# A change to a kernel

A Trainium2 kernel in Tile. Each change is traced through the code before it is run; then its result is given, and at the end why.

## The inputs

From the reference program:

~~~python
D_MODEL = 1024
BATCH = 1
SEQ = 512
DEPTH = 1
HEAD_DIM = 64
N_HEADS_A = 8
N_KV_A = 2
N_HEADS_B = 8
N_KV_B = 2
WIDTH_A = N_HEADS_A * HEAD_DIM
WIDTH_B = N_HEADS_B * HEAD_DIM
MIX_WIDTH = WIDTH_A + WIDTH_B
Q_BLOCK = 128
WINDOW = 128
GRID_W = 64
ROPE_THETA = 10000.0
EPS = 1e-6
D_FF = ((8 * D_MODEL + 3 * 256 - 1) // (3 * 256)) * 256
IN_COLS = (N_HEADS_A + 2 * N_KV_A + N_HEADS_B + 2 * N_KV_B) * HEAD_DIM
SPLITS = tuple(int(s) for s in np.cumsum([WIDTH_A, N_KV_A * HEAD_DIM, N_KV_A * HEAD_DIM,
                                           WIDTH_B, N_KV_B * HEAD_DIM])[:])
PLE_DIM = 256
D_POOL = D_MODEL // 2
POOL_WINDOWS = (2, 4, 8, 16)
N_POOL_GROUPS = len(POOL_WINDOWS)
POOL_GROUP_DIM = D_POOL // N_POOL_GROUPS
SB_HEADS = 8
SB_HEAD_DIM = 64
D_SB = SB_HEADS * SB_HEAD_DIM
D_FF_2 = ((8 * D_MODEL // 3 + 255) // 256) * 256
D_IN = D_POOL + 3 * D_SB + 2 * D_MODEL
RMS_EPS = 1e-6
_drawn_inputs = setup_inputs
def setup_inputs(seed=0):
    out = dict(first_inputs(seed))
    for name, value in second_inputs(seed + 1).items():
        if name != "x":
            out[name + "_2"] = value
    return out
def setup_inputs(seed=0):
    import zlib
    import numpy as np
    out = dict(_drawn_inputs(seed))
    spreads = {}
    factors = {'sink_b': 8.0,
     'norm_mix_2': 7.882,
     'pool_scale_2': 8.0,
     'norm_ffn_2': 19.236,
     'norm_ple_2': 64.0,
     'norm_final_2': 7.431,
     'p_2': 3.765,
     'w_ple_gate_2': 5.641,
     'w_ple_proj_2': 3.772}
    for name, (base, spread) in spreads.items():
        noise = np.random.default_rng([zlib.crc32(name.encode()), seed]).standard_normal(out[name].shape)
        drawn = base * np.exp(spread * noise) if base else spread * noise
        out[name] = __import__('jax').numpy.asarray(drawn.astype(out[name].dtype))
    for name, factor in factors.items():
        out[name] = (out[name] * factor).astype(out[name].dtype)
    return out
~~~

## The kernel

This version passes the check below. Parts that the changes do not touch are left out, as marked.

~~~python
from contextlib import ExitStack
import concourse.bass as bass
import concourse.tile as tile
from concourse import mybir
from concourse._compat import with_exitstack
from concourse.masks import make_identity
F32 = mybir.dt.float32
F32R = mybir.dt.float32r
BF16 = mybir.dt.bfloat16
I32 = mybir.dt.int32
AF = mybir.ActivationFunctionType
ALU = mybir.AluOpType
AX = mybir.AxisListType
PSUM = bass.MemoryType.PSUM
P = 128
S = 512
D = 1024
NT = S // P
NK = D // P
EPS = 1e-6
NEG = -1.0e38
U_BUFS = 21
PRIO_A = 500
PRIO_B = 100
PRIO_S = 500
PRIO_T = 300
PRIO_N = 300
NFIRST = 4
PRIO_O = 300
@with_exitstack
def transformer_pair(ctx: ExitStack, tc: tile.TileContext, A: dict, out: bass.AP, spill: dict):
    nc = tc.nc
    const = ctx.enter_context(tc.tile_pool(name="const", bufs=1))
    rawp = ctx.enter_context(tc.tile_pool(name="rawp", bufs=2))
    up = ctx.enter_context(tc.tile_pool(name="up", bufs=U_BUFS))
    sm = ctx.enter_context(tc.tile_pool(name="sm", bufs=6))
    wt1 = ctx.enter_context(tc.tile_pool(name="wt1", bufs=4))
    BANKS = dict(acc=3, f=2, av=1, tp=2)
    ps_pool = {k: ctx.enter_context(tc.tile_pool(name="ps_" + k, bufs=b, space=PSUM)) for k, b in BANKS.items()}
    block1 = ExitStack()
    xp, rowp = [block1.enter_context(tc.tile_pool(name=n, bufs=b, side="right", reuse_waits="tile"))
                for n, b in (("xp", NT), ("rowp", 2))]
    pl = {}
    phase_stack = [ExitStack()]
    def phase(**bufs):
        phase_stack[0].close()
        phase_stack[0] = ExitStack()
        pl.clear()
        pl["lo"] = nc.vector
        for k, b in bufs.items():
            pl[k] = phase_stack[0].enter_context(
                tc.tile_pool(name=nm(k), bufs=b, reuse_waits="tile"))
        pl["wts"] = [wt1] * 4 + [pl["wt"]] * bufs["wt"] if "wt" in pl else [wt1]
        cnt[2] = -1
    cnt = [0, 0, 0, 0]
    loads = []
    def nm(s):
        cnt[0] += 1
        return f"{s}_{cnt[0]}"
    def u_tile(shape, dt=F32):
        return up.tile(shape, dt, tag="u", name=nm("u"))
    def t_tile(shape, dt=F32):
        return pl["t"].tile(shape, dt, tag="t", name=nm("t"))
    def p_tile(shape, dt=F32):
        return pl["p"].tile(shape, dt, tag="p", name=nm("p"))
    def s_tile(n, tag, dt=F32, bufs=6):
        return sm.tile([P, n], dt, tag=tag, name=nm(tag), bufs=bufs)
    def ps_tile(tag):
        return ps_pool[tag].tile([P, 512], F32, tag=tag, name=nm(tag))
    def acc_tile():
        return ps_tile("acc")
    def any_tile():
        cnt[3] += 1
        return ps_tile(("acc", "f", "acc", "f", "acc", "av")[cnt[3] % 6])
    def tp_tile():
        return ps_tile("tp")
    def av_tile():
        return ps_tile("av")
    def const_in(name, shape, pool=None):
        t = (pool or const).tile(shape, F32, name=nm("c_" + name))
        nc.sync.dma_start(out=t, in_=A[name])
        return t
    def row_in(name):
        t = pl.get("row", rowp).tile([P, D], F32, tag="row", name=nm("row"))
        nc.sync.dma_start(out=t, in_=A[name].partition_broadcast(P))
        return t
    def queue_after(later, earlier):
        tc.add_manual_dep(later.ins, earlier.ins.name,
                          mybir.DependencyInfo(mybir.DependencyClass.NoSync, mybir.DependencyReason.DATA),
                          reason="order")
    def load_w(dram, n=1024, parts=1):
        raw = rawp.tile([P, 1024], F32, tag="raw", name=nm("raw"))
        pools = pl["wts"]
        cnt[2] += 1
        w = pools[cnt[2] % len(pools)].tile([P, 2, 1024], F32R, tag="wt", name=nm("wt"))
        for i in range(parts):
            c = slice(i * n // parts, (i + 1) * n // parts)
            loads.append(nc.sync.dma_start(out=raw[:, c], in_=dram[:, c] if parts > 1 else dram))
            nc.scalar.activation(w[:, 0, c], raw[:, c], AF.Copy)
            pl["lo"].tensor_tensor(w[:, 1, c], raw[:, c], w[:, 0, c].bitcast(F32), op=ALU.subtract)
        return w
    def mm3(ps, st, mv, first, last):
        nc.tensor.matmul(ps, lhsT=st[0], rhs=mv[0], start=first, stop=False)
        nc.tensor.matmul(ps, lhsT=st[0], rhs=mv[1], start=False, stop=False)
        nc.tensor.matmul(ps, lhsT=st[1], rhs=mv[0], start=False, stop=last)
    def rsqrt(ms, n, out_t=None, eps=EPS):
        a = s_tile(n, f"rs_a{n}")
        i = s_tile(n, f"rs_i{n}", I32)
        y = out_t if out_t is not None else s_tile(n, f"rs_y{n}")
        t = s_tile(n, f"rs_t{n}")
        nc.vector.tensor_scalar(a, ms, eps, 0.5, op0=ALU.add, op1=ALU.mult)
        nc.vector.tensor_scalar(i, a.bitcast(I32), 1, None, op0=ALU.logical_shift_right)
        nc.vector.tensor_scalar(
            y.bitcast(I32), i, -1.0, float(0x5F3759DF - (1 << 22) - (1 << 31)),
            op0=ALU.mult, op1=ALU.add)
        for _ in range(3):
            if n == 1:
                nc.vector.scalar_tensor_tensor(t, y, a[:, 0:1], y, op0=ALU.mult, op1=ALU.mult)
            else:
                nc.vector.tensor_tensor(t, y, y, op=ALU.mult)
                nc.vector.tensor_tensor(t, t, a, op=ALU.mult)
            nc.vector.scalar_tensor_tensor(y, t, 1.5, y, op0=ALU.subtract, op1=ALU.mult)
        return y
    def mean_square(x_ap):
        junk = (p_tile if "p" in pl else t_tile)([P, D], BF16)
        ms = s_tile(1, "ms")
        nc.scalar.activation(junk, x_ap, AF.Square, scale=1.0 / 32.0, accum_out=ms)
        return ms
    def transpose_tile(h_t, hT, tt):
        for kq in range(2):
            pt = tp_tile()
            for j in range(4):
                k = kq * 4 + j
                nc.tensor.transpose(pt[:, j * P:(j + 1) * P], h_t[:, k * P:(k + 1) * P], ident)
            split_many([(pt[:, j * P:(j + 1) * P], hT[kq * 4 + j][:, 0, tt * P:(tt + 1) * P],
                         hT[kq * 4 + j][:, 1, tt * P:(tt + 1) * P]) for j in range(4)])
    pending = []
    def flush():
        while pending:
            transpose_tile(*pending.pop(0))
    def new_hT():
        return [u_tile([P, 2, S], F32R) for _ in range(NK)]
    def tok(t, c0, c1):
        return (t[:, 0, c0:c1], t[:, 1, c0:c1])
    def wcols(w, c0, c1):
        return (w[:, 0, c0:c1], w[:, 1, c0:c1])
    def t_mm(ps, w, off, hT, c0, c1):
        n = len(hT)
        for k in range(n):
            mm3(ps[:, :c1 - c0], wcols(w, off + k * P, off + (k + 1) * P), tok(hT[k], c0, c1),
                k == 0, k == n - 1)
    def n_mm(ps, aT, ws, tt, c0=0, n=512):
        for k in range(len(aT)):
            c = (k % 2) * 512 + c0
            mm3(ps[:, :n], tok(aT[k], tt * P, (tt + 1) * P), wcols(ws[k // 2], c, c + n),
                k == 0, k == len(aT) - 1)
    def split_many(parts, scale=None):
        for src, hi, lo in parts:
            if scale is None:
                nc.scalar.activation(hi, src, AF.Copy)
            else:
                nc.scalar.activation(hi, src, AF.Copy, scale=scale)
        for src, hi, lo in parts:
            if scale is None:
                nc.vector.tensor_tensor(lo, src, hi.bitcast(F32), op=ALU.subtract)
            else:
                nc.vector.scalar_tensor_tensor(lo, src, scale, hi.bitcast(F32), op0=ALU.mult, op1=ALU.subtract)
    def split_from(src, hi, lo, scale=None, lo_eng=None):
        if scale is None:
            nc.scalar.activation(hi, src, AF.Copy)
            (lo_eng or nc.vector).tensor_tensor(lo, src, hi.bitcast(F32), op=ALU.subtract)
        else:
            nc.scalar.activation(hi, src, AF.Copy, scale=scale)
            (lo_eng or nc.vector).scalar_tensor_tensor(lo, src, scale, hi.bitcast(F32),
                                                       op0=ALU.mult, op1=ALU.subtract)
    phase(t=5, c0=1, p=10, pt=4, sq=3, c1=1)
    c1 = pl["c1"]
    g_mix = const.tile([P, NK], F32, name="g_mix")
    nc.scalar.dma_start(out=g_mix, in_=A["g_mix_pre"])
    ident = const.tile([P, P], F32, name="ident")
    nc.scalar.preload_act_table_set("exp_and_others")
    make_identity(nc, ident)
    ones = const.tile([P, 1], F32, name="ones")
    nc.vector.memset(ones, 1.0)
    xT = []
    g0 = [ps_tile(t) for t in ("acc", "acc", "acc", "f")]
    for kp in range(4):
# ... lines 188 to 199 left out
    ctab = pl["c0"].tile([P, NT, 3, 64], F32, name="ctab")
    stab = pl["c0"].tile([P, NT, 3, 64], F32, name="stab")
    gqk = pl["c0"].tile([P, 4, 64], F32, name="gqk")
    msx = const.tile([P, NT], F32, name="msx")
    x_t = []
# ... lines 205 to 211 left out
        for t, nme in ((ctab, "cosB"), (stab, "sinB")):
            nc.sync.dma_start(out=t[:, :, 2], in_=A[nme])
        for i, nme in enumerate(("q_norm_a", "k_norm_a")):
# ... lines 215 to 221 left out
    def load_x():
        for tt in range(NT):
            xt = xp.tile([P, D], F32, tag="x", name=nm("x"))
            x_t.append(xt)
            queue_after(nc.sync.dma_start(out=xt, in_=A["x"][tt * P:(tt + 1) * P, :]), loads[-1])
            nc.scalar.activation(p_tile([P, D], BF16), xt, AF.Square, scale=1.0 / 32.0, accum_out=msx[:, tt:tt + 1])
    def load_q(n):
        for _ in range(n):
            wq[2].append(load_w(A["w_in"][8 + len(wq[2])]))
# ... lines 231 to 233 left out
    rx = const.tile([P, NT], F32, name="rx")
    rsqrt(msx, NT, rx)
    rx2 = const.tile([P, NT], F32, name="rx2")
    nc.vector.tensor_tensor(rx2, rx, rx, op=ALU.mult)
    rx8 = const.tile([P, NT], F32, name="rx8")
    nc.vector.tensor_scalar(rx8, rx, 0.125, None, op0=ALU.mult)
    nrx8 = const.tile([P, NT], F32, name="nrx8")
    nc.vector.tensor_scalar(nrx8, rx, -0.125, None, op0=ALU.mult)
    def rope(dst, src, ct, st, e1, e2):
        t1 = t_tile(list(dst.shape))
        d = [slice(None)] * (len(dst.shape) - 1)
        lo, hi = tuple(d + [slice(0, 32)]), tuple(d + [slice(32, 64)])
        e1.tensor_tensor(t1, src, ct, op=ALU.mult)
        nc.vector.tensor_tensor(dst[lo], src[hi], st[lo], op=ALU.mult)
        nc.vector.tensor_tensor(dst[hi], src[lo], st[hi], op=ALU.mult)
        e2.tensor_tensor(dst, dst, t1, op=ALU.add)
    def head_scale(src, H, tt):
        sq = t_tile([P, H, 64])
        nc.scalar.activation(sq, src, AF.Square, scale=0.125)
        m = s_tile(H, f"hms{H}")
        nc.vector.tensor_reduce(m, sq, axis=AX.X, op=ALU.add)
        nc.vector.tensor_scalar(m, m, rx2[:, tt:tt + 1], None, op0=ALU.mult)
        return rsqrt(m, H)
    KT = [u_tile([P, 2, S], F32R) for _ in range(4)]
    VT = [c1.tile([P, 4, 64], F32, name=f"v1_{tt}") for tt in range(NT)]
    rk4 = c1.tile([P, NT, 4], F32, name="rk4")
    mk = const.tile([P, NT, 2], F32, name="mk")
    kn = []
    for tt in range(NT):
        ps = g0[tt]
# ... lines 264 to 278 left out
    for tt in range(NT):
# ... lines 280 to 282 left out
        pt = tp_tile()
# ... lines 284 to 287 left out
    scA = const.tile([P, 8, NT], F32, name="scA")
    QT = [[u_tile([P, 2, 2, 256], F32R) for _ in range(4)] for _ in range(2)]
    def q_group(ws, tt, ti, tag):
        ps = ps_tile(tag)
# ... lines 292 to 300 left out
        pt = tp_tile()
# ... lines 302 to 305 left out
        src = pt.rearrange("p (b a c) -> p b a c", b=2, a=2)
        parts = []
        for b in range(2):
            for s in range(2):
                r = slice(s * 64, s * 64 + 64)
                o = slice(64 - s * 64, 128 - s * 64)
                Q = QT[tt // 2][ti + b]
                parts.append((src[r, b], Q[r, :, s, c], Q[o, :, s, c]))
        split_many(parts)
    def stack_q(Q, src, c0, c1):
        parts = []
        for s in range(2):
            r = slice(s * 64, s * 64 + 64)
            o = slice(64 - s * 64, 128 - s * 64)
            parts.append((src[r], Q[r, s, c0:c1], Q[o, s, c0:c1]))
        return parts
    def q_view(half, ti, hp):
        return QT[half][ti + hp // 2][:, hp % 2]
    sink = const.tile([P, 8], F32, name="sink")
    nc.sync.dma_start(out=sink, in_=A["sink_b"].partition_broadcast(P))
    nsink = const.tile([P, 8], F32, name="nsink")
# ... lines 327 to 329 left out
    def out_pair(o, g, half, hp):
        sq = pl["sq"].tile([P, 256], F32, tag="sq", name=nm("sq"))
        nc.scalar.activation(sq, o, AF.Square)
        sqs = sq_t.setdefault((g, half), [])
        if 0 < hp < 4 - half:
            nc.vector.tensor_tensor(sqs[0], sqs[0], sq, op=ALU.add)
        else:
            sqs.append(sq)
        if hp % 2 == 0:
            OT[g, half, hp // 2] = u_tile([P, 2, 2, 256], F32R)
        t = OT[g, half, hp // 2][:, hp % 2]
        split_from(o, t[:, 0], t[:, 1], scale=g_grp[:, 4 * g + hp:4 * g + hp + 1])
    def pt_tile(shape):
        return pl["pt"].tile(shape, F32, tag="pt", name=nm("pt"))
    def a_weights(h, half):
        hp, s, kv = h // 2, h % 2, h // 4
        Q = q_view(half, 0, hp)
        mx, den = s_tile(2, "mx"), s_tile(2, "den")
        sps, pn = [], []
# ... lines 349 to 386 left out
    def b_unit(hp, half, o):
        kv = hp // 2
        Q = q_view(half, 2, hp)
        inner = 1 - half
        slots = [(0, 1 - inner), (0, inner), (1, inner), (1, 1 - inner)]
        mx = s_tile(4, "mx")
        ps_l = {}
        for i, (s, j) in enumerate(slots):
            tt = 2 * half + j
            a, b = max(tt - 1, 0), min(tt + 1, NT - 1)
            W = (b - a + 1) * P
# ... lines 398 to 408 left out
        def by_head(t):
            return t.rearrange("p (s j) -> p s j", s=2)
# ... lines 411 to 430 left out
        for n, kc in enumerate(both + (third,)):
# ... lines 432 to 436 left out
            W = len(use) * P
            PT = pt_tile([P, S])
# ... lines 439 to 443 left out
    rg = const.tile([P, 8], F32, name="rg")
    def group_rstd(g, half):
        pst = tp_tile()
        for j in range(2):
            for i, sq in enumerate(sq_t[g, half]):
                nc.tensor.matmul(pst[:, j:j + 1], lhsT=sq[:, j * P:(j + 1) * P], rhs=ones,
                                 start=i == 0, stop=i == len(sq_t[g, half]) - 1, skip_group_check=True)
        gms = s_tile(2, "gms")
        nc.vector.tensor_scalar(gms, pst[:, 0:2], 1.0 / 512.0, None, op0=ALU.mult)
        c = 4 * g + 2 * half
        rsqrt(gms, 2, rg[:, c:c + 2])
    mixed = {}
    def w_out_part(g, cg, tt, ws, tag):
        half, j = tt // 2, tt % 2
        if g == 1 and cg == 0:
            mixed[tt] = u_tile([P, D])
        m = mixed[tt][:, cg * 512:cg * 512 + 512]
        ps = ps_tile(tag)
# ... lines 462 to 471 left out
    def q_fill(ti, tt, tag="f"):
        if ti not in wq:
            wq[ti] = [load_w(A["w_in"][4 + kp]) for kp in range(4)]
        q_group(wq[ti], tt, ti, tag)
    wo = {}
    def wo_fill(g, cg, tt, tag="f"):
        if (g, cg, tt // 2) not in wo:
            wo[g, cg, tt // 2] = [load_w(A["w_out"][cg, kp]) for kp in ((0, 1), (2, 3))[g]]
        w_out_part(g, cg, tt, wo[g, cg, tt // 2], tag)
    def norm_fill(tt):
        if tt == 0:
            rows[0] = (row_in("norm_mix_post"), row_in("norm_ffn_pre"))
        post_norm_then_pre(nc, mixed[tt], x_t[tt], *rows[0], mean_square, rsqrt)
    hT = []
    def tr_fill(tt):
        if tt == 0:
            hT.extend(new_hT())
        transpose_tile(mixed[tt], hT, tt)
    rows = [None]
    load_q(4 - len(wq[2]))
    for tt in range(NT):
        q_fill(2, tt, ("acc", "f")[tt % 2])
    def wo_list(g, tts):
        return [(wo_fill, g, cg, tt) for cg in range(2) for tt in tts]
    quiet = wo_list(1, (2, 3)) + [(fn, tt) for fn in (norm_fill, tr_fill) for tt in range(2)]
    FILL = [dict(zip((0, 1, 4, 6, 8, 9, 10, 11), [(q_fill, 0, tt) for tt in range(NT)] + wo_list(1, (0, 1)))),
            dict(zip(range(12), wo_list(0, (0, 1)) + quiet))]
    def fill(half):
        if cnt[1] in FILL[half]:
            fn, *a = FILL[half][cnt[1]]
            fn(*a)
        cnt[1] += 1
    for half in range(2):
        cnt[1] = 0
# ... lines 506 to 525 left out
    for tt in (2, 3):
        for cg in range(2):
            wo_fill(0, cg, tt, "f" if tt == 2 else "acc")
    phase(wf=2, t=6, wt=3)
    pl["wts"] = [pl["wf"]] * 2 + [pl["wt"]] * 2 + [wt1] * 4
    cnt[2] = -1
    silus = []
    SPLITS = ((0, 6), (6, 14), (14, 22))
    def glu(hT, wg, wu, gt, halves):
        for c0, c1 in halves:
            n = c1 - c0
            pg, pu = any_tile(), any_tile()
            t_mm(pg, wg, 0, hT, c0, c1)
            t_mm(pu, wu, 0, hT, c0, c1)
            s = t_tile([P, S])
            silus.append(nc.scalar.activation(s[:, :n], pg[:, :n], AF.Silu))
            nc.vector.tensor_tensor(s[:, :n], s[:, :n], pu[:, :n], op=ALU.mult)
            split_from(s[:, :n], gt[:, 0, c0:c1], gt[:, 1, c0:c1], lo_eng=nc.gpsimd)
    def ffn(hT, wgate, wup, wdown, evac, between):
        for si, (f0, f1) in enumerate(SPLITS):
            gT = []
            fs = list(range(f0, f1))
            nfirst = NFIRST if si == 0 else 0
            pl["lo"] = nc.vector if si else nc.gpsimd
            for f in fs:
                gT.append(u_tile([P, 2, S], F32R))
            head = [(load_w(wgate[f]), load_w(wup[f])) for f in fs[:nfirst]]
            if si == 0:
                pl["lo"] = nc.vector
                for fn, *a in between.get(-1, ()):
                    fn(*a)
            for c0, c1 in ((0, 256), (256, 512)):
                for i in range(nfirst):
                    for fn, *a in between.get((i, c0), ()):
                        fn(*a)
                    glu(hT, head[i][0], head[i][1], gT[i], ((c0, c1),))
            for i, f in enumerate(fs[nfirst:]):
                glu(hT, load_w(wgate[f]), load_w(wup[f]), gT[nfirst + i], ((0, 512),))
            nkp = (f1 - f0) // 2
            ws = [[load_w(wdown[cg, f0 // 2 + kp]) for kp in range(nkp)] for cg in range(2)]
            for tt in range(NT):
                pss = []
                for cg in range(2):
                    ps = any_tile()
                    n_mm(ps, gT, ws[cg], tt)
                    pss.append(ps)
                evac(si, tt, pss)
    acc1 = [None] * NT
    hT2 = [None]
    def evac1(si, tt, pss):
        if si == 0:
            acc1[tt] = u_tile([P, D])
        for cg in range(2):
            c = slice(cg * 512, cg * 512 + 512)
            if si == 0:
                nc.vector.tensor_copy(acc1[tt][:, c], pss[cg])
            else:
                nc.vector.tensor_tensor(acc1[tt][:, c], pss[cg], acc1[tt][:, c], op=ALU.add)
        if si == 2:
            if tt == 0:
                hT2[0] = new_hT()
                rows[0] = (row_in("norm_ffn_post"), row_in("norm_mix_2"))
            m, xt = acc1[tt], x_t[tt]
            post_norm_then_pre(nc, m, xt, rows[0][0], rows[0][1], mean_square, rsqrt)
            nc.sync.dma_start(out=spill["x2"][tt], in_=xt)
            flush()
            pending.append((m, hT2[0], tt))
    def late_norm(tt):
        with tc.high_priority(offset=PRIO_N):
            norm_fill(tt)
    ffn(hT, A["w_gate"], A["w_up"], A["w_down"], evac1,
        {-1: [(late_norm, 2), (late_norm, 3)], (1, 0): [(tr_fill, 2)], (0, 256): [(tr_fill, 3)]})
    hT = hT2[0]
    phase_stack[0].close()
    block1.close()
    phase(v=4, t=4, ta=2, kl=2, nx=4, o=2, p=7, pt=3, c2=1)
    tables = nc.scalar.preload_act_table_set("natural_log_exp_and_others")
    for i in silus:
        queue_after(tables, i)
    restart = pl["c2"].tile([P, S], F32, name="restart")
    nc.gpsimd.memset(restart, 1.0)
    nc.gpsimd.memset(restart[:, 256:257], 0.0)
    KLs = [pl["kl"].tile([P, 2, S], F32R, tag="kl", name=nm("kl")) for _ in range(2)]
    for t in KLs:
        nc.gpsimd.memset(t.rearrange("p a b -> p (a b)").bitcast(F32), 0.0)
    V2 = [pl["v"].tile([P, 8, P], F32R, tag="v", name=nm("v")) for _ in range(NT)]
    ws = [load_w(A["w_v"][kp]) for kp in range(4)]
    for tt in range(NT):
        ps = ps_tile("f")
# ... lines 615 to 618 left out
    def u_part(f):
        w = load_w(A["w_u"][f])
        ps = ps_tile("f")
        t_mm(ps, w, 0, hT, 0, S)
        uT = pl["nx"].tile([P, 16 + S], F32, tag="nx", name=nm("nx"))
        nc.gpsimd.memset(uT[:, 0:16], 0.0)
        nc.scalar.activation(uT[:, 16:], ps, AF.Copy)
        return uT
    def pool_group(g, uT):
        w = 2 << g
        cur = uT
        for lv in range(g + 1):
            sh = 1 << lv
            nx = pl["nx"].tile([P, 16 + S], F32, tag="nx", name=nm("nx"))
# ... lines 633 to 641 left out
        pT = u_tile([P, 2, S], F32R)
        split_from(po, pT[:, 0], pT[:, 1])
        return pT
    def o_tile(n=S):
        return pl["o"].tile([P, n], F32, tag="o", name=nm("o"))
    def av_evac(av, o, s, c0=0, n=S):
        t = pl["ta"].tile([P, S], F32, tag="ta", name=nm("ta"))
        r = slice(s * 64, s * 64 + 64)
        nc.scalar.activation(t[0:64, :n], av[64:128, :n], AF.Copy)
        nc.vector.tensor_tensor(o[r, c0:c0 + n], av[0:64, :n], t[0:64, :n], op=ALU.add)
    def half_transposes(pn, kcs):
        PT = []
        for b in range(len(kcs) // 2):
# ... lines 655 to 660 left out
            t = pl["pt"].tile([P, 2, 2, 256], F32R, tag="pt", name=nm("pt"))
# ... lines 662 to 664 left out
        return PT
    def half_av(av, v, PT, kc, first, last):
        t = PT[kc // 2]
        nc.tensor.matmul(av[:, :256], lhsT=v, rhs=t[:, 0, kc % 2], start=first, stop=False)
        nc.tensor.matmul(av[:, :256], lhsT=v, rhs=t[:, 1, kc % 2], start=False, stop=last)
    yb, exps = [], []
    def sb_qk(hp):
        Q = u_tile([P, 2, S], F32R)
        KH = u_tile([P, 2, S], F32R)
        KL = KLs[hp % 2]
        wq = load_w(A["w_q"][hp])
        wk = load_w(A["w_k"][hp])
        ps = ps_tile("f")
        t_mm(ps, wq, 0, hT, 0, 512)
        split_many(stack_q(Q, ps, 0, S), scale=0.125)
        ps = ps_tile("f")
# ... lines 681 to 693 left out
        def keep_causal(t, fill):
            v = t[:, :n] if nq == 1 else t[:, :n].rearrange("p (a b) -> p a b", a=nq)
            if nq == 1:
                v, pt = t[:, q_base:q_base + P], [[-1, P]]
                nc.gpsimd.affine_select(out=v, in_=v, pattern=pt, compare_op=ALU.is_gt, fill=fill,
                                        base=0, channel_multiplier=1)
            else:
                nc.gpsimd.affine_select(out=v, in_=v, pattern=pat, compare_op=ALU.is_gt, fill=fill,
                                        base=q_base, channel_multiplier=1)
# ... lines 703 to 715 left out
        def logits(z, tt, c0, W):
            q0, q1 = tt * P, (tt + 1) * P
            nc.tensor.matmul(z[:, c0:c0 + W], lhsT=Q[:, s, q0:q1], rhs=KH[:, s, :W], start=True, stop=False,
                             skip_group_check=True)
            nc.tensor.matmul(z[:, c0:c0 + W], lhsT=Q[:, s, q0:q1], rhs=KL[:, s, :W], start=False, stop=True,
                             skip_group_check=True)
# ... lines 722 to 736 left out
    def sb_out(hp, s, half, o, pn, kcs):
        PT = half_transposes(pn, kcs)
        av = av_tile()
        for kc in kcs:
            half_av(av, V2[kc][:, 2 * hp + s], PT, kc, kc == 0, kc == kcs[-1])
        av_evac(av, o, s, 256 * half, 256)
    def gate(name, f):
        wg = load_w(A["w_" + name][f])
        pg = ps_tile("f")
        t_mm(pg, wg, 0, hT, 0, 512)
        t = t_tile([P, S])
        (nc.vector.tensor_copy if f % 2 else nc.scalar.copy)(t, pg)
        nc.sync.dma_start(out=spill[name][f], in_=t)
# ... lines 750 to 753 left out
    def u_fill(g):
        pooled[g] = pool_group(g, u_part(g))
    def pool_fill(g):
        ps = ps_tile("f")
        t_mm(ps, wpl, g * P, [pooled[g]], 0, 512)
        ya[g] = u_tile([P, 2, S], F32R)
        split_from(ps, ya[g][:, 0], ya[g][:, 1], scale=pool_sc[:, g:g + 1])
    def gate_fill(_):
        gate(*gates.pop(0))
    U, Y, G = u_fill, pool_fill, gate_fill
# ... lines 764 to 786 left out
    for f2 in range(4):
        wb = load_w(A["w_branch_a"][f2])
        pa.append(u_tile([P, 2, S]))
        for fi in range(2):
            ps = ps_tile("f")
            t_mm(ps, wb, fi * 512, ya, 0, 512)
            nc.scalar.copy(pa[f2][:, fi], ps)
    phase(wt=5, t=8, row=2, pT=2)
    mT = [u_tile([P, 2, S], F32R) for _ in range(NK)]
    for f2 in range(4):
        wb = load_w(A["w_branch_b"][f2])
# ... lines 798 to 812 left out
    g_ffn = row_in("norm_ffn_2")
    ws = [[load_w(A["w_out_2"][cg, kp]) for kp in range(4)] for cg in range(2)]
    hT = new_hT()
    x_t = []
    for tt in range(NT):
        xt = u_tile([P, D])
        nc.sync.dma_start(out=xt, in_=spill["x2"][tt])
        for cg in range(2):
# ... lines 821 to 825 left out
        hn = u_tile([P, D])
        scale_rows(nc, hn, xt, r, g_ffn)
        flush()
        pending.append((hn, hT, tt))
        x_t.append(xt)
    pT = []
    for k in range(2):
        raw = t_tile([P, S])
        nc.sync.dma_start(out=raw, in_=A["pT"][k])
        t = pl["pT"].tile([P, 2, S], F32R, tag="pT", name=nm("pT"))
        split_from(raw, t[:, 0], t[:, 1])
        pT.append(t)
    hT3 = [None]
    def evac2(si, tt, pss):
        xt = x_t[tt]
        for cg in range(2):
            c = slice(cg * 512, cg * 512 + 512)
            nc.vector.tensor_tensor(xt[:, c], pss[cg], xt[:, c], op=ALU.add)
        if si == 2:
            if tt == 0:
                hT3[0] = new_hT()
                rows[0] = row_in("norm_ple_2")
            r = rsqrt(mean_square(xt), 1)
            hn = u_tile([P, D])
            scale_rows(nc, hn, xt, r, rows[0])
            flush()
            pending.append((hn, hT3[0], tt))
    ffn(hT, A["w_ffn_gate"], A["w_ffn_up"], A["w_ffn_down"], evac2, {(2, 0): [(flush,)]})
    hT = hT3[0]
    wp = [load_w(A["w_ple_proj"][cg]) for cg in range(2)]
    pp = []
    for tt in range(NT):
        t = u_tile([P, D])
        for cg in range(2):
# ... lines 860 to 866 left out
    ws = [[load_w(A["w_ple_gate"][cg, kp]) for kp in range(4)] for cg in range(2)]
    for tt in range(NT):
        xt = x_t[tt]
# ... lines 870 to 872 left out
        for n, (c0, c1) in enumerate(parts):
# ... lines 874 to 892 left out
    phase_stack[0].close()
def scale_rows(nc, out, x, r, g):
    for c in (slice(0, 512), slice(512, 1024)):
        nc.vector.scalar_tensor_tensor(out[:, c], x[:, c], r, g[:, c], op0=ALU.mult, op1=ALU.mult)
def post_norm_then_pre(nc, m, xt, g_post, g_pre, mean_square, rsqrt):
    r = rsqrt(mean_square(m), 1)
    nc.vector.scalar_tensor_tensor(m, m, r, g_post, op0=ALU.mult, op1=ALU.mult)
    nc.vector.tensor_tensor(xt, xt, m, op=ALU.add)
    r2 = rsqrt(mean_square(xt), 1)
    scale_rows(nc, m, xt, r2, g_pre)
def _arrays(inputs):
    import numpy as np
    def c(a):
        return np.ascontiguousarray(a)
    def natural(w):
        K, N = w.shape
        return c(w.reshape(K // 256, 2, 128, N // 512, 512).transpose(3, 0, 2, 1, 4)
                 .reshape(N // 512, K // 256, 128, 1024))
    def stationary(w):
        K, N = w.shape
        return c(w.reshape(K // 128, 128, N // 128, 128).transpose(2, 1, 0, 3).reshape(N // 128, 128, K))
    def pair(a):
        n = a.shape[0]
        return c(a.reshape(n // 2, 2, 128, 512).transpose(0, 2, 1, 3).reshape(n // 2, 128, 1024))
# ... lines 917 to 921 left out
    w2 = i["w_in_2"][0]
# ... lines 923 to 927 left out
    ang_b = t.astype(f4)[:, None] * fb
    def table(fn, ang, sign):
        v = fn(ang.astype(np.float64)).astype(f4)
        v = np.concatenate([sign * v, v], axis=1).astype(f4)
        return c(v.reshape(4, 128, 64).transpose(1, 0, 2))
# ... lines 933 to 938 left out
    return {
# ... lines 940 to 950 left out
        "w_gate": stationary(i["w_gate"][0]),
        "w_up": stationary(i["w_up"][0]),
        "w_down": natural(i["w_down"][0]),
        "norm_ffn_post": c(i["norm_ffn_post"][0]),
# ... lines 955 to 970 left out
        "w_ffn_down": natural(i["w_ffn_down_2"][0]),
# ... lines 972 to 982 left out
def _build(arrays):
    import concourse.bacc as bacc
    nc = bacc.Bacc("TRN2", target_bir_lowering=False, num_devices=1)
    aps = {}
    for name, a in arrays.items():
        aps[name] = nc.dram_tensor("in_" + name, a.shape, mybir.dt.from_np(a.dtype), kind="ExternalInput").ap()
    out = nc.dram_tensor("out_y", (S, D), F32, kind="ExternalOutput").ap()
    spill = {
        "x2": nc.dram_tensor("spill_x2", (NT, P, D), F32, kind="Internal").ap(),
        "ga": nc.dram_tensor("spill_ga", (NK, P, S), F32, kind="Internal").ap(),
        "gb": nc.dram_tensor("spill_gb", (NK, P, S), F32, kind="Internal").ap(),
    }
    with tile.TileContext(nc) as tc:
        transformer_pair(tc, aps, out, spill)
    return nc
def kernel(**inputs):
    from concourse.bass_utils import run_bass_kernel_spmd
    arrays = _arrays(inputs)
    nc = _build(arrays)
    r = run_bass_kernel_spmd(nc, [{"in_" + k: v for k, v in arrays.items()}], core_ids=[0])
    return r.results[0]["out_y"].reshape(1, S, D)
~~~

## The check

Each version is built for the chip and then run in the instruction-level simulator with its race detector on. The run must end, and the outputs must be finite and agree with the reference within bounds. A version can fail by a data race, a semaphore race, a deadlock, NaN or inf, wrong values, a read of memory that it has not written, or a refusal by the build. The simulator fills memory that was never written with NaN and refuses most reads of bytes that still belong to an earlier tile. Tile gives a tile its slot at its first write; tiles of one tag take their slots in the order in which the code first writes them, while other ready work may be reordered; a deadlock over slots is found when the kernel is built. The race detector takes semaphore waits and drains, with what follows from them, as order. Queue order serves between TensorE's matmuls and transposes, except in the row-tile case below; on another engine it does not order a compute instruction's write after an earlier compute instruction's read, whatever the distance. It also counts as data races, when nothing orders them, two engines on one PSUM bank and 32-partition quadrant, reads included; two matmuls from different row tiles of one tiling mode into one bank and quadrant; and two Pool instructions in which different Q7 cores both read or both write the same 16 partitions, the cores being counted from each operand's start partition. A wait on an engine's compute instruction covers its earlier compute instructions. Most reads of SBUF or PSUM bytes last written under another tensor's name are refused, padding included.

## Change 1, to the kernel above

~~~diff
--- before.py
+++ after.py
@@ -25,7 +25,7 @@
 PRIO_S = 500
 PRIO_T = 300
 PRIO_N = 300
-NFIRST = 4
+NFIRST = 6
 PRIO_O = 300
 @with_exitstack
 def transformer_pair(ctx: ExitStack, tc: tile.TileContext, A: dict, out: bass.AP, spill: dict):
@@ -52,7 +52,7 @@
                 tc.tile_pool(name=nm(k), bufs=b, reuse_waits="tile"))
         pl["wts"] = [wt1] * 4 + [pl["wt"]] * bufs["wt"] if "wt" in pl else [wt1]
         cnt[2] = -1
-    cnt = [0, 0, 0, 0]
+    cnt = [0, 0, 0, 0, 0]
     loads = []
     def nm(s):
         cnt[0] += 1
@@ -173,6 +173,249 @@
             nc.scalar.activation(hi, src, AF.Copy, scale=scale)
             (lo_eng or nc.vector).scalar_tensor_tensor(lo, src, scale, hi.bitcast(F32),
                                                        op0=ALU.mult, op1=ALU.subtract)
+    silus = []
+    GROUPS = (4, 4, 4, 4)
+    NF = 22
+    def any8():
+        cnt[3] += 1
+        return ps_tile(("acc", "f", "acc", "tp", "acc", "f", "av", "tp")[cnt[3] % 8])
+    def load_raw(dram):
+        pools = pl["raws"]
+        cnt[4] += 1
+        raw = pools[cnt[4] % len(pools)].tile([P, 1024], F32, tag="raw", name=nm("raw"))
+        loads.append(nc.sync.dma_start(out=raw, in_=dram))
+        return raw
+    def w8(src):
+        pools = pl["wts"]
+        cnt[2] += 1
+        w = pools[cnt[2] % len(pools)].tile([P, 2, 1024], F32R, tag="wt", name=nm("wt"))
+        split_from(src, w[:, 0], w[:, 1])
+        return w
+    def w4(src):
+        w = u_tile([P, 2, 512], F32R)
+        split_from(src, w[:, 0], w[:, 1])
+        return w
+    def flat(t):
+        return t.rearrange("p a b -> p (a b)")
+    def sums(b11, b12, b21, b22):
+        e = pl["e"]
+        ta, tb = (e.tile([P, 2, 512], F32, tag="e", name=nm("e")) for _ in range(2))
+        add = nc.gpsimd.tensor_tensor
+        add(ta[:, 0], b11, b12, op=ALU.add)
+        add(tb[:, 0], ta[:, 0], b22, op=ALU.add)
+        add(tb[:, 1], b12, b22, op=ALU.add)
+        wb = w8(flat(tb))
+        add(ta[:, 1], tb[:, 0], b21, op=ALU.add)
+        wa = w8(flat(ta))
+        return wb, wa
+    def left_tiles():
+        X = {}
+        for n in ("a11", "a12"):
+            X[n] = [u_tile([P, 2, 2, 256], F32R) for _ in range(2)]
+        return X
+    def left_late(X):
+        for n in ("a22", "p1", "s2", "s3", "p4"):
+            X[n] = [pl["sh"].tile([P, 2, 2, 256], F32R, tag="sh", name=nm("sh")) for _ in range(2)]
+    def left_block(X, n, src, j):
+        pt = tp_tile()
+        for k in range(4):
+            nc.tensor.transpose(pt[:, k * P:(k + 1) * P], src[:, k * P:(k + 1) * P], ident)
+        v = pt.rearrange("p (a k c) -> p a k c", a=2, k=2)
+        c = slice(j * P, (j + 1) * P)
+        split_many([(v[:, a], X[n][a][:, :, 0, c], X[n][a][:, :, 1, c]) for a in range(2)])
+    def left_raw(X, h, j):
+        left_block(X, "a11", h[:, 0:512], j)
+        left_block(X, "a12", h[:, 512:1024], j)
+    def left_rest(X, h0, h1, j):
+        c1, c2 = u_tile([P, 2, 512]), u_tile([P, 2, 512])
+        sub = nc.vector.tensor_tensor
+        sub(c1[:, 0], h1[:, 0:512], h1[:, 512:1024], op=ALU.subtract)
+        sub(c1[:, 1], h0[:, 0:512], c1[:, 0], op=ALU.subtract)
+        left_block(X, "s2", c1[:, 1], j)
+        sub(c2[:, 0], h0[:, 0:512], h1[:, 0:512], op=ALU.subtract)
+        left_block(X, "s3", c2[:, 0], j)
+        left_block(X, "p1", c1[:, 0], j)
+        left_block(X, "a22", h1[:, 512:1024], j)
+        sub(c2[:, 1], h0[:, 512:1024], c1[:, 1], op=ALU.subtract)
+        left_block(X, "p4", c2[:, 1], j)
+    def prod(ps, w, off, X, first):
+        for k in range(4):
+            x = X[k // 2][:, k % 2]
+            st = wcols(w, off + k * P, off + (k + 1) * P)
+            mv = (x[:, 0], x[:, 1])
+            for n, (a, b) in enumerate(((0, 0), (0, 1), (1, 0))):
+                nc.tensor.matmul(ps[:, :256], lhsT=st[a], rhs=mv[b], start=first and k == 0 and n == 0,
+                                 stop=k == 3 and n == 2, skip_group_check=True)
+    def silu(out, src):
+        silus.append(nc.scalar.activation(out, src, AF.Silu))
+    def glu_head(X, E, wg, f):
+        G = load_raw(wg[f])
+        w = w8(G)
+        ps = any8()
+        prod(ps, w, 0, X["a11"], True)
+        nc.scalar.activation(E[:, 0], ps[:, :256], AF.Copy)
+        prod(ps, w, 512, X["a12"], False)
+        silu(E[:, 2], ps[:, :256])
+    def glu(X, E, wg, wu, f, dst):
+        h = slice(0, 256)
+        tt = nc.vector.tensor_tensor
+        G, Uw = load_raw(wg[f]), load_raw(wu[f])
+        head = E is not None
+        if not head:
+            E = pl["ee"].tile([P, 4, 256], F32, tag="ee", name=nm("ee"))
+            wG = w8(G)
+        wb, wa = sums(G[:, 0:512], Uw[:, 0:512], G[:, 512:1024], Uw[:, 512:1024])
+        w22 = w4(Uw[:, 512:1024])
+        if not head:
+            pp = any8()
+            prod(pp, wG, 0, X["a11"], True)
+            nc.scalar.activation(E[:, 0], pp[:, h], AF.Copy)
+        up = t_tile([P, 2, 256])
+        pn = any8()
+        prod(pn, wb, 0, X["s2"], True)
+        tt(E[:, 1], pn[:, h], E[:, 0], op=ALU.subtract)
+        pq = any8()
+        prod(pq, wb, 512, X["s3"], True)
+        tt(up[:, 1], E[:, 1], pq[:, h], op=ALU.subtract)
+        pr = any8()
+        prod(pr, wa, 0, X["p1"], True)
+        tt(up[:, 1], pr[:, h], up[:, 1], op=ALU.add)
+        prod(pq, wa, 512, X["a22"], False)
+        tt(E[:, 3], pq[:, h], E[:, 1], op=ALU.subtract)
+        silu(E[:, 3], E[:, 3])
+        if not head:
+            prod(pp, wG, 512, X["a12"], False)
+            silu(E[:, 2], pp[:, h])
+        prod(pr, w22, 0, X["p4"], False)
+        tt(up[:, 0], pr[:, h], E[:, 1], op=ALU.add)
+        tt(dst, E[:, 2:4].rearrange("p a b -> p (a b)"), flat(up), op=ALU.mult)
+    def down_left(ra, last):
+        rb = u_tile([P, 4, 256])
+        sub = nc.gpsimd.tensor_tensor
+        sub(rb[:, 0], ra[:, 1], ra[:, 3], op=ALU.subtract)
+        sub(rb[:, 1], ra[:, 0], rb[:, 0], op=ALU.subtract)
+        sub(rb[:, 2], ra[:, 0], ra[:, 1], op=ALU.subtract)
+        sub(rb[:, 3], ra[:, 2], rb[:, 1], op=ALU.subtract)
+        T = [u_tile([P, 2, 2, 256], F32R) for _ in range(3)]
+        t0 = last if last is not None else u_tile([P, 2, 2, 256], F32R)
+        i0 = 0 if last is None else 1
+        split_from(ra[:, 0], t0[:, 0, i0], t0[:, 1, i0])
+        for t, src in ((T[0], flat(ra[:, 2:4])), (T[1], flat(rb[:, 0:2])), (T[2], flat(rb[:, 2:4]))):
+            split_from(src, t[:, 0].rearrange("p a b -> p (a b)"), t[:, 1].rearrange("p a b -> p (a b)"))
+        names = dict(a11=(t0, i0), a12=(T[0], 0), a22=(T[0], 1), p1=(T[1], 0), s2=(T[1], 1), s3=(T[2], 0), p4=(T[2], 1))
+        return t0, names
+    def down_weights(wdown, f1, f2):
+        K1, K2 = load_raw(wdown[f1]), load_raw(wdown[f2])
+        w11 = w4(K1[:, 0:512])
+        wb, wa = sums(K1[:, 0:512], K1[:, 512:1024], K2[:, 0:512], K2[:, 512:1024])
+        return dict(b11=(w11, 0), t2=(wb, 0), t3=(wb, 512), t1=(wa, 0), t4=(wa, 512)), K2
+    def down7(wdown, fs, left, acc, fresh):
+        n = len(left)
+        W, K2 = zip(*[down_weights(wdown, fs[i], fs[n + i]) for i in range(n)])
+        tt = nc.vector.tensor_tensor
+        pt = nc.gpsimd.tensor_tensor
+        lo, hi = slice(0, 512), slice(512, 1024)
+        def product(banks, x, b, first):
+            for j in range(2):
+                for i in range(n):
+                    t, a = left[i][x]
+                    w, off = W[i][b]
+                    st = (t[:, 0, a, j * P:(j + 1) * P], t[:, 1, a, j * P:(j + 1) * P])
+                    mv = wcols(w, off, off + 512)
+                    for m, (u, v) in enumerate(((0, 0), (0, 1), (1, 0))):
+                        nc.tensor.matmul(banks[j], lhsT=st[u], rhs=mv[v], start=first and i == 0 and m == 0,
+                                         stop=i == n - 1 and m == 2, skip_group_check=True)
+        bp = [any8() for _ in range(2)]
+        product(bp, "a11", "b11", True)
+        v = [t_tile([P, 512]) for _ in range(2)]
+        for j in range(2):
+            nc.scalar.activation(v[j], bp[j], AF.Copy)
+        bn = [any8() for _ in range(2)]
+        product(bn, "s2", "t2", True)
+        for j in range(2):
+            tt(v[j], bn[j], v[j], op=ALU.subtract)
+        bq = [any8() for _ in range(2)]
+        product(bq, "s3", "t3", True)
+        wv = [t_tile([P, 512]) for _ in range(2)]
+        for j in range(2):
+            tt(wv[j], v[j], bq[j], op=ALU.subtract)
+            if not fresh:
+                pt(acc[2 + j][:, hi], acc[2 + j][:, hi], wv[j], op=ALU.add)
+                pt(acc[2 + j][:, lo], acc[2 + j][:, lo], v[j], op=ALU.subtract)
+                pt(acc[j][:, hi], acc[j][:, hi], v[j], op=ALU.add)
+        br = [any8() for _ in range(2)]
+        product(br, "p1", "t1", True)
+        for j in range(2):
+            tt(acc[2 + j][:, hi], br[j], wv[j] if fresh else acc[2 + j][:, hi], op=ALU.add)
+        product(bq, "a22", "t4", False)
+        for j in range(2):
+            if fresh:
+                tt(acc[2 + j][:, lo], bq[j], v[j], op=ALU.subtract)
+            else:
+                tt(acc[2 + j][:, lo], bq[j], acc[2 + j][:, lo], op=ALU.add)
+        for i in range(n):
+            w2 = w8(K2[i])
+            W[i].update(b21=(w2, 0), b22=(w2, 512))
+        product(bp, "a12", "b21", False)
+        for j in range(2):
+            if fresh:
+                nc.scalar.activation(acc[j][:, lo], bp[j], AF.Copy)
+            else:
+                tt(acc[j][:, lo], bp[j], acc[j][:, lo], op=ALU.add)
+        product(br, "p4", "b22", False)
+        for j in range(2):
+            tt(acc[j][:, hi], br[j], v[j] if fresh else acc[j][:, hi], op=ALU.add)
+    def ffn(X, wgate, wup, wdown, acc, fresh, late, evac):
+        heads = {}
+        pl["lo"] = nc.vector
+        for f in range(NFIRST):
+            heads[f] = u_tile([P, 4, 256])
+            glu_head(X, heads[f], wgate, f)
+            for fn, *a in late.get(f, ()):
+                fn(*a)
+        held = []
+        def release():
+            nonlocal fresh
+            while held:
+                down7(wdown, *held.pop(), acc, fresh)
+                fresh = False
+        f0 = 0
+        for n in GROUPS:
+            fs, left, last = list(range(f0, f0 + n)), [], None
+            for i in range(n // 2):
+                ra = u_tile([P, 4, 256])
+                for half, f in ((0, fs[i]), (1, fs[n // 2 + i])):
+                    glu(X, heads.get(f), wgate, wup, f, flat(ra[:, 2 * half:2 * half + 2]))
+                    if i == 0 and half == 0:
+                        release()
+                last, names = down_left(ra, last if i % 2 else None)
+                left.append(names)
+            held.append((fs, left))
+            f0 += n
+        gT = []
+        for f in range(f0, NF):
+            g = t_tile([P, S])
+            glu(X, None, wgate, wup, f, g)
+            if f == f0:
+                release()
+            gT.append(u_tile([P, 2, S], F32R))
+            split_from(g, gT[-1][:, 0], gT[-1][:, 1])
+        ws = []
+        for i, f in enumerate(range(f0, NF)):
+            raw = load_raw(wdown[f])
+            if i < 4:
+                w = w8(raw)
+                ws.append((wcols(w, 0, 512), wcols(w, 512, 1024)))
+            else:
+                ws.append([wcols(w4(raw[:, c:c + 512]), 0, 512) for c in (0, 512)])
+        for tt in range(NT):
+            pss = []
+            for cg in range(2):
+                ps = any_tile()
+                for i, t in enumerate(gT):
+                    mm3(ps, tok(t, tt * P, (tt + 1) * P), ws[i][cg], i == 0, i == len(gT) - 1)
+                pss.append(ps)
+            evac(tt, pss)
     phase(t=5, c0=1, p=10, pt=4, sq=3, c1=1)
     c1 = pl["c1"]
     g_mix = const.tile([P, NK], F32, name="g_mix")
@@ -482,11 +725,11 @@
         if tt == 0:
             rows[0] = (row_in("norm_mix_post"), row_in("norm_ffn_pre"))
         post_norm_then_pre(nc, mixed[tt], x_t[tt], *rows[0], mean_square, rsqrt)
-    hT = []
+    hX = {}
     def tr_fill(tt):
         if tt == 0:
-            hT.extend(new_hT())
-        transpose_tile(mixed[tt], hT, tt)
+            hX.update(left_tiles())
+        left_raw(hX, mixed[tt], tt)
     rows = [None]
     load_q(4 - len(wq[2]))
     for tt in range(NT):
@@ -526,78 +769,38 @@
     for tt in (2, 3):
         for cg in range(2):
             wo_fill(0, cg, tt, "f" if tt == 2 else "acc")
-    phase(wf=2, t=6, wt=3)
-    pl["wts"] = [pl["wf"]] * 2 + [pl["wt"]] * 2 + [wt1] * 4
-    cnt[2] = -1
-    silus = []
-    SPLITS = ((0, 6), (6, 14), (14, 22))
-    def glu(hT, wg, wu, gt, halves):
-        for c0, c1 in halves:
-            n = c1 - c0
-            pg, pu = any_tile(), any_tile()
-            t_mm(pg, wg, 0, hT, c0, c1)
-            t_mm(pu, wu, 0, hT, c0, c1)
-            s = t_tile([P, S])
-            silus.append(nc.scalar.activation(s[:, :n], pg[:, :n], AF.Silu))
-            nc.vector.tensor_tensor(s[:, :n], s[:, :n], pu[:, :n], op=ALU.mult)
-            split_from(s[:, :n], gt[:, 0, c0:c1], gt[:, 1, c0:c1], lo_eng=nc.gpsimd)
-    def ffn(hT, wgate, wup, wdown, evac, between):
-        for si, (f0, f1) in enumerate(SPLITS):
-            gT = []
-            fs = list(range(f0, f1))
-            nfirst = NFIRST if si == 0 else 0
-            pl["lo"] = nc.vector if si else nc.gpsimd
-            for f in fs:
-                gT.append(u_tile([P, 2, S], F32R))
-            head = [(load_w(wgate[f]), load_w(wup[f])) for f in fs[:nfirst]]
-            if si == 0:
-                pl["lo"] = nc.vector
-                for fn, *a in between.get(-1, ()):
-                    fn(*a)
-            for c0, c1 in ((0, 256), (256, 512)):
-                for i in range(nfirst):
-                    for fn, *a in between.get((i, c0), ()):
-                        fn(*a)
-                    glu(hT, head[i][0], head[i][1], gT[i], ((c0, c1),))
-            for i, f in enumerate(fs[nfirst:]):
-                glu(hT, load_w(wgate[f]), load_w(wup[f]), gT[nfirst + i], ((0, 512),))
-            nkp = (f1 - f0) // 2
-            ws = [[load_w(wdown[cg, f0 // 2 + kp]) for kp in range(nkp)] for cg in range(2)]
-            for tt in range(NT):
-                pss = []
-                for cg in range(2):
-                    ps = any_tile()
-                    n_mm(ps, gT, ws[cg], tt)
-                    pss.append(ps)
-                evac(si, tt, pss)
-    acc1 = [None] * NT
+    def ffn_phase():
+        phase(sh=10, raw2=1, wt=1, t=5, ee=1, e=3)
+        pl["wts"] = [wt1] * 4 + [pl["wt"]]
+        pl["raws"] = [rawp] * 2 + [pl["raw2"]]
+    for tt in (2, 3):
+        with tc.high_priority(offset=PRIO_N):
+            norm_fill(tt)
+    for tt in range(NT):
+        nc.sync.dma_start(out=spill["x1"][tt], in_=x_t[tt])
+    block1.close()
+    ffn_phase()
+    left_late(hX)
+    acc1 = [u_tile([P, D]) for _ in range(NT)]
     hT2 = [None]
-    def evac1(si, tt, pss):
-        if si == 0:
-            acc1[tt] = u_tile([P, D])
+    def evac1(tt, pss):
         for cg in range(2):
             c = slice(cg * 512, cg * 512 + 512)
-            if si == 0:
-                nc.vector.tensor_copy(acc1[tt][:, c], pss[cg])
-            else:
-                nc.vector.tensor_tensor(acc1[tt][:, c], pss[cg], acc1[tt][:, c], op=ALU.add)
-        if si == 2:
-            if tt == 0:
-                hT2[0] = new_hT()
-                rows[0] = (row_in("norm_ffn_post"), row_in("norm_mix_2"))
-            m, xt = acc1[tt], x_t[tt]
-            post_norm_then_pre(nc, m, xt, rows[0][0], rows[0][1], mean_square, rsqrt)
-            nc.sync.dma_start(out=spill["x2"][tt], in_=xt)
-            flush()
-            pending.append((m, hT2[0], tt))
-    def late_norm(tt):
-        with tc.high_priority(offset=PRIO_N):
-            norm_fill(tt)
-    ffn(hT, A["w_gate"], A["w_up"], A["w_down"], evac1,
-        {-1: [(late_norm, 2), (late_norm, 3)], (1, 0): [(tr_fill, 2)], (0, 256): [(tr_fill, 3)]})
+            nc.vector.tensor_tensor(acc1[tt][:, c], pss[cg], acc1[tt][:, c], op=ALU.add)
+        if tt == 0:
+            hT2[0] = new_hT()
+            rows[0] = [pl["e"].tile([P, D], F32, tag="e", name=nm("row")) for _ in range(2)]
+            for t, nme in zip(rows[0], ("norm_ffn_post", "norm_mix_2")):
+                nc.sync.dma_start(out=t, in_=A[nme].partition_broadcast(P))
+        m, xt = acc1[tt], load_raw(spill["x1"][tt])
+        post_norm_then_pre(nc, m, xt, rows[0][0], rows[0][1], mean_square, rsqrt)
+        nc.sync.dma_start(out=spill["x2"][tt], in_=xt)
+        flush()
+        pending.append((m, hT2[0], tt))
+    def rest1(j):
+        left_rest(hX, mixed[j], mixed[2 + j], j)
+    ffn(hX, A["w_gate"], A["w_up"], A["w_down"], acc1, True, {2: [(rest1, 0)], 4: [(rest1, 1)]}, evac1)
     hT = hT2[0]
-    phase_stack[0].close()
-    block1.close()
     phase(v=4, t=4, ta=2, kl=2, nx=4, o=2, p=7, pt=3, c2=1)
     tables = nc.scalar.preload_act_table_set("natural_log_exp_and_others")
     for i in silus:
@@ -791,7 +994,7 @@
             ps = ps_tile("f")
             t_mm(ps, wb, fi * 512, ya, 0, 512)
             nc.scalar.copy(pa[f2][:, fi], ps)
-    phase(wt=5, t=8, row=2, pT=2)
+    phase(wt=5, t=8, row=2)
     mT = [u_tile([P, 2, S], F32R) for _ in range(NK)]
     for f2 in range(4):
         wb = load_w(A["w_branch_b"][f2])
@@ -812,8 +1015,10 @@
             split_from(gb, mT[f][:, 0], mT[f][:, 1])
     g_ffn = row_in("norm_ffn_2")
     ws = [[load_w(A["w_out_2"][cg, kp]) for kp in range(4)] for cg in range(2)]
-    hT = new_hT()
-    x_t = []
+    hX = left_tiles()
+    x_t, h_t = [], []
+    def raw2(tt):
+        left_raw(hX, h_t[tt], tt)
     for tt in range(NT):
         xt = u_tile([P, D])
         nc.sync.dma_start(out=xt, in_=spill["x2"][tt])
@@ -825,9 +1030,33 @@
         r = rsqrt(mean_square(xt), 1)
         hn = u_tile([P, D])
         scale_rows(nc, hn, xt, r, g_ffn)
+        if tt in (1, 2):
+            raw2(tt - 1)
+        h_t.append(hn)
+        x_t.append(xt)
+    ffn_phase()
+    left_late(hX)
+    hT3 = [None]
+    def evac2(tt, pss):
+        xt = x_t[tt]
+        for cg in range(2):
+            c = slice(cg * 512, cg * 512 + 512)
+            nc.vector.tensor_tensor(xt[:, c], pss[cg], xt[:, c], op=ALU.add)
+        if tt == 0:
+            hT3[0] = new_hT()
+            rows[0] = pl["e"].tile([P, D], F32, tag="e", name=nm("row"))
+            nc.sync.dma_start(out=rows[0], in_=A["norm_ple_2"].partition_broadcast(P))
+        r = rsqrt(mean_square(xt), 1)
+        hn = u_tile([P, D])
+        scale_rows(nc, hn, xt, r, rows[0])
         flush()
-        pending.append((hn, hT, tt))
-        x_t.append(xt)
+        pending.append((hn, hT3[0], tt))
+    def rest2(j):
+        left_rest(hX, h_t[j], h_t[2 + j], j)
+    ffn(hX, A["w_ffn_gate"], A["w_ffn_up"], A["w_ffn_down"], x_t, False,
+        {1: [(rest2, 0)], 3: [(rest2, 1)]}, evac2)
+    hT = hT3[0]
+    phase(wt=5, t=8, row=2, pT=2)
     pT = []
     for k in range(2):
         raw = t_tile([P, S])
@@ -835,23 +1064,6 @@
         t = pl["pT"].tile([P, 2, S], F32R, tag="pT", name=nm("pT"))
         split_from(raw, t[:, 0], t[:, 1])
         pT.append(t)
-    hT3 = [None]
-    def evac2(si, tt, pss):
-        xt = x_t[tt]
-        for cg in range(2):
-            c = slice(cg * 512, cg * 512 + 512)
-            nc.vector.tensor_tensor(xt[:, c], pss[cg], xt[:, c], op=ALU.add)
-        if si == 2:
-            if tt == 0:
-                hT3[0] = new_hT()
-                rows[0] = row_in("norm_ple_2")
-            r = rsqrt(mean_square(xt), 1)
-            hn = u_tile([P, D])
-            scale_rows(nc, hn, xt, r, rows[0])
-            flush()
-            pending.append((hn, hT3[0], tt))
-    ffn(hT, A["w_ffn_gate"], A["w_ffn_up"], A["w_ffn_down"], evac2, {(2, 0): [(flush,)]})
-    hT = hT3[0]
     wp = [load_w(A["w_ple_proj"][cg]) for cg in range(2)]
     pp = []
     for tt in range(NT):
@@ -950,7 +1162,7 @@
         "norm_ffn_pre": c(i["norm_ffn_pre"][0]),
         "w_gate": stationary(i["w_gate"][0]),
         "w_up": stationary(i["w_up"][0]),
-        "w_down": natural(i["w_down"][0]),
+        "w_down": c(i["w_down"][0].reshape(22, 128, 1024)),
         "norm_ffn_post": c(i["norm_ffn_post"][0]),
         "pT": c(i["p_2"][0, 0].T.reshape(2, 128, 512)),
         "norm_mix_2": c(i["norm_mix_2"][0]),
@@ -968,7 +1180,7 @@
         "norm_ffn_2": c(i["norm_ffn_2"][0]),
         "w_ffn_gate": stationary(i["w_ffn_gate_2"][0]),
         "w_ffn_up": stationary(i["w_ffn_up_2"][0]),
-        "w_ffn_down": natural(i["w_ffn_down_2"][0]),
+        "w_ffn_down": c(i["w_ffn_down_2"][0].reshape(22, 128, 1024)),
         "norm_ple_2": c(i["norm_ple_2"][0]),
         "w_ple_gate": natural(i["w_ple_gate_2"][0]),
         "w_ple_proj": natural(i["w_ple_proj_2"][0])[:, 0],
@@ -988,6 +1200,7 @@
         aps[name] = nc.dram_tensor("in_" + name, a.shape, mybir.dt.from_np(a.dtype), kind="ExternalInput").ap()
     out = nc.dram_tensor("out_y", (S, D), F32, kind="ExternalOutput").ap()
     spill = {
+        "x1": nc.dram_tensor("spill_x1", (NT, P, D), F32, kind="Internal").ap(),
         "x2": nc.dram_tensor("spill_x2", (NT, P, D), F32, kind="Internal").ap(),
         "ga": nc.dram_tensor("spill_ga", (NK, P, S), F32, kind="Internal").ap(),
         "gb": nc.dram_tensor("spill_gb", (NK, P, S), F32, kind="Internal").ap(),
~~~

### Trace

1. Hunks in order.
 - `NFIRST` goes from 4 to 6 and `cnt` gains index 4, the raw ring counter.
 - New helpers: `any8` (8-step ring over PSUM tags acc/f/tp/av), `load_raw` (tag `raw`), `w8` (`wt`), `w4` (`u`), `sums` (`e`, Pool), `left_*` (`u`, `sh`, `tp`), `prod`, `glu_head`, `glu`, `down_left`, `down_weights`, `down7`, and a new `ffn`.
 - `tr_fill` now fills `hX` instead of `hT`.
 - The old FFN goes. `x_t` spills to `spill["x1"]`, `block1` closes earlier, and `ffn_phase` opens sh=10, raw2=1, wt=1, t=5, ee=1, e=3.
 - The second block gets `left_tiles`, `h_t`, `evac2` and its own `ffn_phase`; `pT` moves later.
 - `w_down` and `w_ffn_down` become `[22,128,1024]`; `x1` is declared.

2. Is the gate/up algebra right? Let A be tokens by features in 2x2 blocks, B11/B21 the halves of `G` and B12/B22 those of `Uw`. `left_rest` gives p1=A21-A22, s2=A11-p1, s3=A11-A21, p4=A12-s2. `sums` gives wb=(B11+B12+B22, B12+B22) and wa=(B11+B12, sum of all four).
 - E1=s2·wb0-A11B11=A11(B12+B22)-(A21-A22)(B11+B12+B22).
 - `up[:,1]`=E1-s3·wb1+p1·wa0=A21B12+A22B22.
 - E3=s3·wb1+A22·all-E1=A21B11+A22B21.
 - `up[:,0]`=pr+p4·B22+E1=A11B12+A12B22.
 - E2 is A11B11+A12B21.
 All four blocks come out, and `E[:, 2:4]` lines up with `up` by token half.

3. Is `down7` the same algebra with accumulation? `ra` holds A11, A21, A12, A22 in slots 0 to 3, and `names` maps T0=(a12,a22), T1=(p1,s2), T2=(s3,p4). The pairs agree: fs[i] with fs[2+i] in both `ffn` and `down7`. When not fresh, acc[2+j] hi gets +wv+br, lo gets -v+bq, acc[j] hi gets +v+br, lo gets +bp. These equal the fresh forms added. On the fresh call both halves of all four `acc1` tiles are written before the tail's `evac1` adds to them, so no unwritten byte is read.

4. Can a restarted PSUM group lose its partial sum? `prod(pr, wa, 0, X["p1"], True)` is read, then `prod(pr, w22, 0, X["p4"], False)` continues. The Trainium skill says a start matmul clears has_written bits over its bank, and that hardware allows a synchronised read of a partial sum in mid-group. Each tile owns its bank, and only the first matmul has start true. Tile serializes the engines on one bank.

5. Can PSUM slots deadlock? `down7` takes 8 `any8` tiles in a row: any 8 consecutive ring steps are acc x3, f x2, tp x2, av x1, exactly the bank counts. `glu` holds at most 4. `release()` runs after a whole `glu`, and `late` transposes run between finished heads. No tile needs a release that comes later in the code.

6. Raw and weight rings. `down7` makes four `load_raw` calls over rawp(2)+raw2(1), with `K2[0]` and `K2[1]` held. Ring start 0: rawp, rawp, raw2, rawp; the last takes K1a's freed slot. Start 1: K2b takes freed K1a or K1b. Start 2: K2b takes raw2 after K1a. All close. `wt`: four live tiles among five slots; `w8(K2[i])` follows the t1 to t4 products, so those tiles are released first. `t`: tail `g` plus v, v, wv, wv is 5, equal to t=5.

7. `u` slots, 21. Heads at `rest1(0)`: mixed 4, a11/a12 4, heads 3, c1/c2 2: 13. First release, in group 1: 4 + head 5 (1) + held 7 + ra 1 + w11 2 + acc 4 = 19. Middle group at i=1: 4+4+7+ra+rb+w22 = 18. Tail weights: gT 6 + acc 4 + w4 4 = 14.
 In `evac1` at tt=1 the flush first writes `hT2`: 6+4+4+8=22, which is above 21. But the split into hT[4..7] follows the kq=1 transposes, the last reads of `acc1[0]`, so that tile is free: 6+4+3+8=21. It fits.

8. `evac2` is tighter. At tt=1: gT 6, w4 4, x_t 4, hn1 1, hT3 8, with hn0 freed: 23 of 21. Is that a deadlock? The blocked instructions are the splits into hT[6] and hT[7]. What frees slots is the tt=2 and tt=3 matmuls, the last readers of gT and the w4 tiles. They write `any_tile` banks only (acc, f, av, none in `tp`), need no `u` slot, and depend on nothing blocked. Eight banks over a ring of six need the tt=0 adds into `xt`, which precede. hn2 queues behind hT[7] in first-write order, but no matmul reads hn2. So the ready matmuls run, ten slots come free, and the chain ends. The old `evac2` at tt=2 came to 8+4+2+8=22 and likewise depended on later work, there the transposes of hn1 in the same call's flush.

9. Space per partition. Fixed: raw 8, u 84, wt1 32 = 124 KiB. Phase: 40+4+8+10+4+12=78. Total 202 KiB = 206848 bytes, against about 208 KiB: about 6000 left for `const` and `sm`. Printed `const` is about 1 KiB (ident 512, scA 128, the rest 32 or less). `sm` holds six copies of 4 to 32 byte tiles; some 22 tags padded to 32 bytes give about 4.2 KiB. It fits narrowly; left-out tags keep this from being exact.

10. Who writes the moved reads? `spill["x1"][tt]` is written from `x_t` after `norm_fill(2)` and `(3)`, and is read in `evac1` under the same DRAM name, which Tile orders. `rows[0]` is replaced from pool `e` at tt=0, two of three slots, and `sums` does not run during evac. a11/a12 tokens come from `tr_fill(0)`, `(1)` or from `raw2(0)`, `(1)`; the s/p blocks from rest j=0,1 at heads 2/4 and 1/3, all before the first `glu`. mT 8 + hX 4 + x_t 4 + h_t 4 = 20 in the w_out_2 loop.

11. Operand legality. Pool `sums`, `down_left` and `pt` adds touch SBUF only, all from partition 0, so each core keeps its own 16 partitions. VectorE ops take at most one PSUM input. Matmul outputs are 256 or 512 columns in one bank. F32R operands come from `split_from` or `split_many`. DVE input pairs start in one quadrant.

12. Removed `between` work: `(2, 0): [(flush,)]` flushed the last `hn`; now `left_rest` transposes that data, and nothing is pending there. The pending tt=3 entries after each FFN are left as before to parts left out.

13. Weighing: no certain fault was found. The riskiest new access is the first write of hT3[6] in `evac2` at 23 wanted `u` slots, closed by the independent matmuls `mm3(ps, tok(t, tt * P, (tt + 1) * P), ...)` of tt=2 and 3. Second is the narrow SBUF total. The forecast is a pass, with slot deadlock or space refusal the residual risks.

Verdict before the run: it passes the check (chance of passing: 73 in 100).

### Result

The version passed the check. It also gave the right result on a Trainium2 chip.

## Why change 1 passed

A near version deadlocked:

~~~text
DeadlockException: Deadlock detected!
Tile wt_1212_6434 (needed by I-6435, InstActivation from kernel.py::170) is waiting for a slot of tag 'wt' of pool 'wt1' (bufs=4); all of that tag's slots are held by wt_1202_6409, wt_1204_6414, wt_1206_6419, wt_1208_6424.
Tile raw_1257_6673 (needed by I-6674, InstDMACopy from kernel.py::186) is waiting for a slot of tag 'raw' of pool 'rawp' (bufs=2); all of that tag's slots are held by raw_1211_6432, raw_1225_6489.
Tile f_1272_6738 (needed by I-6739, InstMatmult from kernel.py::103) is waiting for a slot of tag 'f' of pool 'ps_f' (bufs=2); all of that tag's slots are held by f_1213_6437, f_1238_6528.
[cut]
~~~

From that version to this one:

~~~diff
--- before.py
+++ after.py
@@ -401,5 +401,12 @@
             gT.append(u_tile([P, 2, S], F32R))
             split_from(g, gT[-1][:, 0], gT[-1][:, 1])
-        ws = [w8(load_raw(wdown[f])) for f in range(f0, NF)]
+        ws = []
+        for i, f in enumerate(range(f0, NF)):
+            raw = load_raw(wdown[f])
+            if i < 4:
+                w = w8(raw)
+                ws.append((wcols(w, 0, 512), wcols(w, 512, 1024)))
+            else:
+                ws.append([wcols(w4(raw[:, c:c + 512]), 0, 512) for c in (0, 512)])
         for tt in range(NT):
             pss = []
@@ -407,6 +414,5 @@
                 ps = any_tile()
                 for i, t in enumerate(gT):
-                    mm3(ps, tok(t, tt * P, (tt + 1) * P), wcols(ws[i], cg * 512, cg * 512 + 512),
-                        i == 0, i == len(gT) - 1)
+                    mm3(ps, tok(t, tt * P, (tt + 1) * P), ws[i][cg], i == 0, i == len(gT) - 1)
                 pss.append(ps)
             evac(tt, pss)
~~~

The easiest place to break is the tail of the new `ffn`, where weights 16 to 21, six of them, must all stay live until the last token tile: every `mm3` group over `gT` reads all of `ws`, for each of the four `tt`.

`w8` takes its slots from `pl["wts"] = [wt1] * 4 + [pl["wt"]]` with `wt=1`, so five tiles. The near version built all six with `w8(load_raw(wdown[f]))`. Its message shows it: `wt_1212` waits for tag `wt` of `wt1`, whose four slots are held by `wt_1202`, `wt_1204`, `wt_1206` and `wt_1208`; the fifth tile likely sits in `pl["wt"]`. Those slots are freed only after matmuls that also need the sixth weight. The waits for `raw` and `f` likely follow: `raw_1211` probably feeds `wt_1212`, and `f_1213` is probably an output that cannot finish.

Here `if i < 4` leaves four weights for the five-tile ring. The other two become four half-width `w4` tiles in `u`, so the tail holds `gT` 6 + accumulators 4 + `w4` 4 = 14 of 21 slots before evacuation starts.

The deciding rule, from the message and the code: tiles that must all stay live together, as these weights must across the token tiles, must fit in their tag's slots.

The trace in hindsight. Step 7 counted the deciding split of the tail, with `w4` at 4 tiles, and step 8 followed the same tiles through the evacuation: ten slots of `gT` and `w4` come free without any blocked write. Step 6 counted four live `wt` tiles among five for `down7` only; the tail's four in the same ring were never counted, and step 13 ranked another place as the riskiest. The pass settles the slot doubts of steps 7 and 8 and the space total of step 9, whose `sm` share, "some 22 tags", was a guess resting on left-out lines.

To carry over. When a change keeps a whole set of weights live across a loop over token tiles, count that set against the slots of every pool in its ring, in the remainder path as well as in the main groups.
